# A change to a kernel

A Trainium2 kernel in Tile for eight cores. Each change is traced through the code before it is run; then its result is given, and at the end why.

## The reference

~~~python
import math
import jax, jax.numpy as jnp
from jax import lax
import numpy as np
D_MODEL = 2048
BATCH = 1
SEQ = 256
DEPTH = 2
N_HEADS = 8
N_KV_HEADS = 2
HEAD_DIM = 128
GQA_GROUP = N_HEADS // N_KV_HEADS
ATTN_WIDTH = N_HEADS * HEAD_DIM
KV_WIDTH = N_KV_HEADS * HEAD_DIM
Q_BLOCK = 128
ROPE_THETA = 10000.0
ROPE_PAIRS = HEAD_DIM // 4
N_FOURIER_GROUPS = 8
FOURIER_GROUP_CH = 128
FOURIER_WIDTH = N_FOURIER_GROUPS * FOURIER_GROUP_CH
OFF_Q = 0
OFF_K = OFF_Q + ATTN_WIDTH
OFF_V = OFF_K + KV_WIDTH
OFF_F = OFF_V + KV_WIDTH
OFF_GA = OFF_F + FOURIER_WIDTH
OFF_GF = OFF_GA + D_MODEL
IN_WIDTH = OFF_GF + D_MODEL
D_FF = 5632
CONV_W = 3
N_META = 16
GRID_W = 64
NORM_EPS = 1e-6
kernel_name = "hybrid_gqa_fourier_convffn_encoder"
def _rmsnorm(x, g):
    xf = x.astype(jnp.float32)
    y = xf * lax.rsqrt(jnp.mean(xf * xf, axis=-1, keepdims=True) + NORM_EPS)
    return (y * g.astype(jnp.float32)).astype(x.dtype)
def _rope_half(x, cos, sin):
    x1, x2 = jnp.split(x, 2, axis=-1)
    c = cos[:, None, :]
    s = sin[:, None, :]
    return jnp.concatenate([x1 * c - x2 * s, x1 * s + x2 * c], axis=-1)
def _rope_2d(x, cos_r, sin_r, cos_c, sin_c):
    half = HEAD_DIM // 2
    return jnp.concatenate([_rope_half(x[..., :half], cos_r, sin_r),
                            _rope_half(x[..., half:], cos_c, sin_c)], axis=-1)
def _attend_block(qb, k, v):
    scale = 1.0 / math.sqrt(HEAD_DIM)
    s = jnp.einsum('bqkgd,bskd->bkgqs', qb, k, preferred_element_type=jnp.float32) * scale
    p = jax.nn.softmax(s, axis=-1).astype(v.dtype)
    return jnp.einsum('bkgqs,bskd->bqkgd', p, v)
def _dwconv3_centred(u, w, b):
    up = jnp.pad(u, ((0, 0), (1, 1), (0, 0)))
    return up[:, :-2] * w[0] + up[:, 1:-1] * w[1] + up[:, 2:] * w[2] + b
def setup_float32(seed: int = 0) -> dict:
    key = jax.random.key(0)
    ks = jax.random.split(key, 16)
    f32 = jnp.float32
    n = lambda k, shape, fan_in: jax.random.normal(k, shape, f32) * (fan_in ** -0.5)
    return {
        "x": jax.random.normal(ks[0], (BATCH, SEQ, D_MODEL), f32),
        "meta_tokens": jax.random.normal(ks[1], (N_META, D_MODEL), f32),
        "norm_mix": 1.0 + 0.05 * jax.random.normal(ks[2], (DEPTH, D_MODEL), f32),
        "norm_ffn": 1.0 + 0.05 * jax.random.normal(ks[3], (DEPTH, D_MODEL), f32),
        "w_in": n(ks[4], (DEPTH, D_MODEL, IN_WIDTH), D_MODEL),
        "b_gate": 0.02 * jax.random.normal(ks[5], (DEPTH, 2 * D_MODEL), f32),
        "q_norm": 1.0 + 0.05 * jax.random.normal(ks[6], (DEPTH, HEAD_DIM), f32),
        "k_norm": 1.0 + 0.05 * jax.random.normal(ks[7], (DEPTH, HEAD_DIM), f32),
        "w_attn_br": n(ks[8], (DEPTH, ATTN_WIDTH, D_MODEL), ATTN_WIDTH),
        "w_four": n(ks[9], (DEPTH, FOURIER_WIDTH, D_MODEL), FOURIER_WIDTH),
        "w_out": n(ks[10], (DEPTH, D_MODEL, D_MODEL), D_MODEL),
        "w_up": n(ks[11], (DEPTH, D_MODEL, 2 * D_FF), D_MODEL),
        "w_conv": n(ks[12], (DEPTH, CONV_W, D_FF), CONV_W),
        "b_conv": 0.02 * jax.random.normal(ks[13], (DEPTH, D_FF), f32),
        "w_down": n(ks[14], (DEPTH, D_FF, D_MODEL), D_FF),
    }
def reference_float32(x, meta_tokens, norm_mix, norm_ffn, w_in, b_gate, q_norm, k_norm,
              w_attn_br, w_four, w_out, w_up, w_conv, b_conv, w_down):
    B, n_tok, D = x.shape
    ROWS = n_tok // GRID_W
    L = n_tok + N_META
    n_blocks = n_tok // Q_BLOCK
    f32 = jnp.float32
    rows = jnp.repeat(jnp.arange(ROWS, dtype=f32), GRID_W)
    cols = jnp.tile(jnp.arange(GRID_W, dtype=f32), ROWS)
    zeros_meta = jnp.zeros((N_META,), f32)
    pos_r = jnp.concatenate([zeros_meta, rows])
    pos_c = jnp.concatenate([zeros_meta, cols])
    inv_freq = 1.0 / (ROPE_THETA ** (jnp.arange(ROPE_PAIRS, dtype=f32) / ROPE_PAIRS))
    ang_r = pos_r[:, None] * inv_freq[None, :]
    ang_c = pos_c[:, None] * inv_freq[None, :]
    cos_r, sin_r = jnp.cos(ang_r).astype(x.dtype), jnp.sin(ang_r).astype(x.dtype)
    cos_c, sin_c = jnp.cos(ang_c).astype(x.dtype), jnp.sin(ang_c).astype(x.dtype)
    meta = jnp.broadcast_to(meta_tokens.astype(x.dtype)[None], (B, N_META, D))
    h_stream = jnp.concatenate([meta, x], axis=1)
    for i in range(DEPTH):
        h = _rmsnorm(h_stream, norm_mix[i])
        proj = h @ w_in[i]
        q = proj[..., OFF_Q:OFF_K].reshape(B, L, N_HEADS, HEAD_DIM)
        k = proj[..., OFF_K:OFF_V].reshape(B, L, N_KV_HEADS, HEAD_DIM)
        v = proj[..., OFF_V:OFF_F].reshape(B, L, N_KV_HEADS, HEAD_DIM)
        f = proj[..., OFF_F:OFF_GA]
        gates = proj[..., OFF_GA:] + b_gate[i]
        g_attn = jax.nn.sigmoid(gates[..., :D])
        g_four = jax.nn.sigmoid(gates[..., D:])
        q = _rope_2d(_rmsnorm(q, q_norm[i]), cos_r, sin_r, cos_c, sin_c)
        k = _rope_2d(_rmsnorm(k, k_norm[i]), cos_r, sin_r, cos_c, sin_c)
        q = q.reshape(B, L, N_KV_HEADS, GQA_GROUP, HEAD_DIM)
        o_meta = _attend_block(q[:, :N_META], k, v).reshape(B, N_META, ATTN_WIDTH)
        q_blocks = q[:, N_META:].reshape(B, n_blocks, Q_BLOCK, N_KV_HEADS, GQA_GROUP, HEAD_DIM)
        q_blocks = jnp.moveaxis(q_blocks, 1, 0)
        o_real = lax.map(lambda qb: _attend_block(qb, k, v), q_blocks)
        o_real = jnp.moveaxis(o_real, 0, 1).reshape(B, n_tok, ATTN_WIDTH)
        attn = jnp.concatenate([o_meta, o_real], axis=1)
        a_br = attn @ w_attn_br[i]
        fg = f.reshape(B, L, N_FOURIER_GROUPS, FOURIER_GROUP_CH).astype(jnp.float32)
        fr = jnp.fft.fft2(fg, axes=(1, 3), norm="ortho").real.astype(x.dtype)
        s_br = fr.reshape(B, L, FOURIER_WIDTH) @ w_four[i]
        merged = g_attn * a_br + g_four * s_br
        h_stream = h_stream + merged @ w_out[i]
        h2 = _rmsnorm(h_stream, norm_ffn[i])
        up = h2 @ w_up[i]
        u_gate = _dwconv3_centred(up[..., :D_FF], w_conv[i], b_conv[i])
        u_val = up[..., D_FF:]
        h_stream = h_stream + (jax.nn.silu(u_gate) * u_val) @ w_down[i]
    return h_stream[:, N_META:]
_drawn_inputs = setup_float32
def setup_float32(seed=0):
    import zlib
    import numpy as np
    out = dict(_drawn_inputs(seed))
    spreads = {}
    factors = {'b_gate': 8.0, 'q_norm': 8.0, 'k_norm': 8.0, 'b_conv': 4.121}
    for name, (base, spread) in spreads.items():
        noise = np.random.default_rng([zlib.crc32(name.encode()), seed]).standard_normal(out[name].shape)
        drawn = base * np.exp(spread * noise) if base else spread * noise
        out[name] = __import__('jax').numpy.asarray(drawn.astype(out[name].dtype))
    for name, factor in factors.items():
        out[name] = (out[name] * factor).astype(out[name].dtype)
    return out
def setup_inputs():
    return {k: jnp.asarray(v).astype(jnp.bfloat16) for k, v in setup_float32(0).items()}
def reference(**inputs):
    out = reference_float32(**{k: v.astype(jnp.float32) for k, v in inputs.items()})
    return jax.tree.map(lambda v: v.astype(jnp.bfloat16), out)
~~~

## The kernel

This version passes the check below. Parts that the changes do not touch are left out, as marked.

~~~python
from contextlib import ExitStack
# ... lines 2 to 7 stand in the diff
AF = mybir.ActivationFunctionType
OP = mybir.AluOpType
AX = mybir.AxisListType
E = mybir.EngineType
L = 272
D = 2048
EPS = 1e-6
ALL = ("core_a", "core_b", "hbm")
KT = [(0, 128), (128, 128), (256, 16)]
NMAX = 146
RNG = [
    dict(win=[(0, 146), (146, 272)], mid=[(0, 146), (146, 272)], out=[(0, 145), (145, 272)]),
    dict(win=[(0, 145), (145, 272)], mid=[(15, 145), (145, 272)], out=[(16, 144), (144, 272)]),
]
LOADS_IN_FLIGHT = 3
def input_shard_spec():
    return {
# ... lines 25 to 31 stand in the diff
    }
def _constants():
    rows = np.concatenate([np.zeros(16), np.repeat(np.arange(4), 64)])
# ... lines 35 to 42 left out
    cs = np.concatenate([np.cos(a), np.sin(a)], 1)
# ... lines 44 to 46 left out
    cl = np.zeros((128, 3, 2, L))
# ... lines 48 to 55 left out
    tail = cl[0:16, 2].reshape(16, -1).astype(np.float16)
# ... lines 57 to 59 left out
def kernel(tc, ins, outs):
    nc = tc.nc
    out = outs[0]
    sp, act, dve, pool, pe = nc.sync, nc.scalar, nc.vector, nc.gpsimd, nc.tensor
# ... lines 64 to 66 left out
    tail_d = nc.inline_tensor(tail_np, name="c_tail")
# ... lines 68 to 77 left out
    ):
# ... lines 79 to 81 left out
        def psum(name="b"):
            return pp.tile([128, 512], F32, name=name, tag="b")
        def grid(p, k, n):
            return p[:, 0:k * n].rearrange("p (k n) -> p k n", k=k)
# ... lines 86 to 92 stand in the diff
        vr0 = cp.tile([16, 128], BF, name="vr0")
        xm2 = sta.tile([128, 256], BF, name="xm2")
        act.dma_start(out=vr0[:], in_=ins["norm_mix"][0].rearrange("(k p) -> k p", p=128))
        sp.dma_start(out=xt[:, 0], in_=x[0, 0:128])
        act.dma_start(out=full[:], in_=full_d[:, :])
        act.dma_start(out=xm[:], in_=meta[:, :])
        sp.dma_start(out=xt[:, 1], in_=x[0, 128:256])
        act.dma_start(out=xm2[:], in_=meta[:, :].rearrange("t (c f) -> (t c) f", c=8))
# ... lines 101 to 112 stand in the diff
            loads.append(i)
        def cols(l, name, src, off, n, base=0, flight=LOADS_IN_FLIGHT):
            t = W[name]
# ... lines 116 to 120 left out
        wi, wu, wd = ins["w_in"], ins["w_up"], ins["w_down"]
        def load_in(l):
            first = l == 0
# ... lines 124 to 126 left out
            cols(l, "q", wi, pid * 128, 128, flight=fl)
            if first:
                sp.dma_start(out=rot[:], in_=rot_d[:, :])
            cols(l, "k", wi, (pid // 4) * 128 + 1024, 128, flight=fl)
            cols(l, "v", wi, (pid // 4) * 128 + 1280, 128, flight=fl)
# ... lines 132 to 138 stand in the diff
            cols(l, "wf", ins["w_four"], 0, 256, flight=fl)
            cols(l, "wa", ins["w_attn_br"], 0, 256, flight=fl)
            cols(l, "wo", ins["w_out"], 0, 256, flight=fl)
        def load_up(l, part):
            if part == 0:
                cols(l, "G0", wu, pid * 704, 256)
            else:
                cols(l, "GV", wu, pid * 704 + 256, 448)
# ... lines 147 to 156 stand in the diff
        load_down(0)
# ... lines 158 to 165 stand in the diff
        one32 = cp.tile([128, 128], F32, name="one32")
        epsb = cp.tile([128, 1], F32, name="epsb")
        dummy = cp.tile([128, 1], F32, name="dummy")
        ss = ap.tile([128, 3], F32, name="ss")
        pool.memset(epsb[:], EPS)
        pool.memset(oneb[:], 1.0)
        pool.memset(ones128[:], 1.0 / 128)
        pool.memset(one8[:], 1.0 / 2048)
# ... lines 174 to 182 stand in the diff
                pool.dma_start(out=vr1[r:r + 2, :],
                               in_=ins["b_gate"][l, bass.ds(pidp * 256 + 2048 * g, 256)].rearrange("(k p) -> k p", p=128))
# ... lines 185 to 190 left out
        pool.dma_start(out=xo, in_=x[0, :, bass.ds(pidp * 256, 256)].rearrange("(t p) c -> p t c", p=128))
        pool.dma_start(out=xmo, in_=meta[:, bass.ds(pidp * 256, 256)])
        cosT, sinT = rot[:, 0:L], rot[:, L:2 * L]
# ... lines 194 to 211 stand in the diff
                pe.matmul(p[:, (k % 4) * 128:(k % 4 + 1) * 128], xt[:, i, k * 128:(k + 1) * 128], idb[:], start=True,
                          stop=True)
            o = 16 + 128 * i
            if on_dve:
                dve.tensor_tensor(out=h0[:, 4 * kb:4 * kb + 4, o:o + 128], in0=grid(p, 4, 128),
# ... lines 217 to 223 left out
        p = psum("pm")
        for k in range(16):
            pe.matmul(p[:, k * 16:(k + 1) * 16], xm[:, k * 128:(k + 1) * 128], idb[:16, :16], start=True, stop=True)
        dve.tensor_tensor(out=h0[:, :, 0:16], in0=grid(p, 16, 16), in1=g0[:].unsqueeze(2).to_broadcast([128, 16, 16]),
                          op=OP.mult)
# ... lines 229 to 234 stand in the diff
        rp = ap.tile([128, L], F32, name="rp")
        rpi = ap.tile([128, L], F32, name="rpi")
        cc_ = ap.tile([128, L], F32, name="cc_")
# ... lines 238 to 274 left out
        hs = ap.tile([128, 2, L], F32, name="hs")
        gr = ap.tile([128, 2, L], F32, name="gr")
        st_pool.__exit__(None, None, None)
        lp = stack.enter_context(tc.sbuf_pool(name="late", bufs=1, reuse_waits="tile"))
        sets = [[ap.tile([128, 16 * NMAX], BF, name=f"set{i}{j}") for j in range(2)] for i in range(3)]
        ssr = [ap.tile([8, NMAX], F32, name=f"ssr{i}") for i in range(6)]
        AG = "R p f -> S p R f"
        groups = [list(range(8))]
        def slots(t, n, dt=BF, base=0):
            v = t[:] if dt == BF else t[:].bitcast(dt)
            return v[:, base:base + 8 * n].rearrange("p (r f) -> p r f", r=8)
        def f32t(name):
            return lp.tile([128, 2 * NMAX], F32, name=name, tag="f", bufs=6)
        def b16t(name, dt=BF):
            return lp.tile([128, 2 * NMAX], dt, name=name, tag="h", bufs=5)
        def v2(t, n):
            return t[:, 0:2 * n].rearrange("p (k n) -> p k n", k=2)
# ... lines 292 to 303 stand in the diff
        class Exchange:
            def __init__(self, cc):
                self.cc, self.n = cc, 0
            def sem(self):
                self.n += 1
                return self.cc.sems[self.n - 1]
            def send(self, dst, src, pattern=AG, kind="repeat", sem=None):
                s = sem or self.sem()
                self.cc.remote_dma_broadcast_einops(dst, src, remote_sem=s, **{kind: pattern})
                return s, dst
            def wait(self, token, *more):
                self.cc.wait_inc(token[0], 16 * (1 + len(more)), acquire=[token[1]] + [t[1] for t in more])
        def gains(gcol, rng):
            a, b = rng
            for j in range(2):
                pool.tensor_scalar(out=gr[:, j, a:b], in0=rp[:, a:b], scalar1=vec[:, gcol + j:gcol + j + 1], scalar2=None,
                                   op0=OP.mult)
        def norm_send(ex, rng, buf):
            a, b = rng
            n = b - a
            pay = b16t("pay", FH)
            sq = b16t("sq")
            dve.tensor_tensor(out=v2(pay, n), in0=hs[:, :, a:b], in1=gr[:, :, a:b], op=OP.mult)
            act.activation(out=v2(sq, n), in_=hs[:, :, a:b], func=AF.Square)
            s = ex.sem()
            t1 = ex.send(slots(buf, 2 * n, FH), pay[:, 0:2 * n], sem=s)
# ... lines 330 to 336 stand in the diff
            return stats
        def norm_recv(ex, rng, token):
            a, b = rng
            n = b - a
            ex.wait(token[0], token[1])
            p = psum("pss2")
            pe.matmul(p[:, 0:n], one8[:], token[2][:, 0:n], start=True, stop=True)
            done = act.activation(out=rp[:, a:b], in_=p[:, 0:n], func=AF.Abs_reciprocal_sqrt, bias=epsb[:])
            dve.tensor_tensor(out=cc_[:, a:b], in0=rp[:, a:b], in1=rpi[:, a:b], op=OP.mult)
            dve.scalar_tensor_tensor(out=rpi[:, a:b], in0=p[:, 0:n], scalar=EPS, in1=rp[:, a:b], op0=OP.add, op1=OP.mult)
            return done
        def mm16(dst, w, m0, rhs, mw=128):
            for k in range(16):
                pe.matmul(dst, w[:, k, m0:m0 + mw], rhs(k), start=k == 0, stop=k == 15)
        def layer(l, ex, hin, arrive):
            win, mid, outr = RNG[l]["win"], RNG[l]["mid"], RNG[l]["out"]
            def rotary():
                for i in range(2):
                    gq = vec[:, 8 + 2 * i + l:9 + 2 * i + l]
# ... lines 356 to 363 stand in the diff
                a, b = mid[h]
                n = b - a
                if j == 0:
                    gp_[name, h] = psum("pg")
                mm16(grid(gp_[name, h], 2, n)[:, j], W[name], j * 128, lambda k: hin(h, k, a - win[h][0], n))
# ... lines 369 to 378 left out
            def gate(name, h, j):
                gate_mm(name, h, j)
                if j == 1:
                    gate_out(name, h)
            wp_ = {}
            def proj(h, pair, j):
# ... lines 385 to 392 left out
                if j == 1 and pair == "qk":
                    t = f32t("tqk")
                    dve.tensor_tensor(out=v2(t, n), in0=grid(p, 2, n), in1=bc2(cc_, a, b), op=OP.mult)
                    sq = b16t("sqq")
                    act.activation(out=sq[:, 0:2 * n], in_=t[:, 0:2 * n], func=AF.Square)
                    t1 = f32t("t1")
                    pool.tensor_tensor(out=v2(t1, n), in0=v2(t, n), in1=rope[:, 0, :, a:b], op=OP.mult)
                    return t, sq, t1
            def qk_norm(h, state):
                a, b = win[h]
                n = b - a
                t, sq, t1 = state
                pr = psum("pqr")
                pe.matmul(pr[:, 0:2 * n], perm32, t[:, 0:2 * n], start=True, stop=True)
                ps = psum("pqs")
                pe.matmul(ps[:, 0:2 * n], ones128[:], sq[:, 0:2 * n], start=True, stop=True)
                rs = f32t("rsq")
                act.activation(out=rs[:, 0:2 * n], in_=ps[:, 0:2 * n], func=AF.Abs_reciprocal_sqrt, bias=epsb[:])
                t2 = f32t("t2")
# ... lines 412 to 435 stand in the diff
                return ex.send(slots(sets[1][0], L), fr[:, 0:L])
            def scores(h):
                a, b = mid[h]
                qt = [(o, min(128, b - o)) for o in range(a, b, 128)]
# ... lines 440 to 450 stand in the diff
                a, b = mid[h]
# ... lines 452 to 464 stand in the diff
            def values(h, e, base):
# ... lines 466 to 488 stand in the diff
                st = [proj(0, "qk", 1), proj(1, "qk", 1)]
                proj(0, "vf", 0)
                qk_norm(0, st[0])
# ... lines 492 to 540 stand in the diff
                a, b = mid[h]
                n = b - a
                p = psum("psb")
# ... lines 544 to 548 left out
            def branch_a(h, pf_):
                a, b = mid[h]
                n = b - a
                ex.wait(ta[h])
# ... lines 553 to 558 left out
                dve.scalar_tensor_tensor(out=ts[:, 0:2 * n], in0=th["gf", h][:, 0:2 * n], scalar=1.0, in1=pf_[:, 0:2 * n],
                                         op0=OP.add, op1=OP.mult)
                tt = f32t("tt")
                dve.scalar_tensor_tensor(out=tt[:, 0:2 * n], in0=th["ga", h][:, 0:2 * n], scalar=1.0, in1=p[:, 0:2 * n],
                                         op0=OP.add, op1=OP.mult)
                mg = b16t("mg")
                dve.tensor_tensor(out=mg[:, 0:2 * n], in0=tt[:, 0:2 * n], in1=ts[:, 0:2 * n], op=OP.add)
# ... lines 566 to 594 stand in the diff
                return lambda k: tcn[h][0][1][:, k // 2, (k % 2) * n:(k % 2) * n + n]
            def conv(h, i, pn, ys):
                oa, ob = outr[h]
                u = U[i // 2][:pn, i % 2]
                c = lambda t: cw[:pn, 3 * l + t, i:i + 1]
                y = v2(ys, ob - oa)[:pn, i % 2]
# ... lines 601 to 607 stand in the diff
                for j, (w, c) in enumerate(tiles):
                    mm16(grid(p, len(tiles), n)[:, j], W[w], c, pays(h))
                return grid(p, len(tiles), n)
            def up_gate(h, i, between=None):
# ... lines 612 to 628 left out
            def up_val(h, t, *tiles):
                a, b = mid[h]
                n = b - a
                oa, ob = outr[h]
                m = ob - oa
                v = up_mm(h, *tiles)
                k = len(tiles)
# ... lines 636 to 787 stand in the diff
~~~

## The check

Each version is built for the chip and then run in the instruction-level simulator with its race detector on. The run must end, and the outputs must be finite and agree with the reference within bounds. A version can fail by a data race, a semaphore race, a deadlock, NaN or inf, wrong values, a read of memory that it has not written, or a refusal by the build. The simulator fills memory that was never written with NaN and refuses most reads of bytes that still belong to an earlier tile. Tile gives a tile its slot at its first write; tiles of one tag take their slots in the order in which the code first writes them, while other ready work may be reordered; a deadlock over slots is found when the kernel is built. The race detector takes semaphore waits and drains, with what follows from them, as order. Queue order serves between TensorE's matmuls and transposes, except in the row-tile case below; on another engine it does not order a compute instruction's write after an earlier compute instruction's read, whatever the distance. It also counts as data races, when nothing orders them, two engines on one PSUM bank and 32-partition quadrant, reads included; two matmuls from different row tiles of one tiling mode into one bank and quadrant; and two Pool instructions in which different Q7 cores both read or both write the same 16 partitions, the cores being counted from each operand's start partition. A wait on an engine's compute instruction covers its earlier compute instructions. Most reads of SBUF or PSUM bytes last written under another tensor's name are refused, padding included.

## Change 1, to the kernel above

~~~diff
--- before.py
+++ after.py
@@ -2,6 +2,7 @@
 import numpy as np
 import concourse.bass as bass
 from concourse import mybir
+from concourse.masks import make_identity
 BF = mybir.dt.bfloat16
 FH = mybir.dt.float16
 F32 = mybir.dt.float32
@@ -25,7 +26,7 @@
         "w_attn_br": (None, None, ALL),
         "w_four": (None, None, ALL),
         "w_out": (None, None, ALL),
-        "w_down": (None, ALL, None),
+        "w_down": (None, None, ALL),
         "norm_ffn": (None, ALL),
         "w_conv": (None, None, ALL),
         "b_conv": (None, ALL),
@@ -86,7 +87,7 @@
         full = cp.tile([128, 272], F32, name="full")
         rot = cp.tile([128, 2 * L], FH, name="rot")
         dft = cp.tile([128, 256 + 4 * L], FH, name="dft")
-        tail = cp.tile([16, 2 * L], FH, name="tail")
+        tail = cp.tile([128, 2 * L], FH, name="tail")
         xt = sta.tile([128, 2, D], BF, name="xt")
         xm = sta.tile([16, D], BF, name="xm")
         x, meta = ins["x"], ins["meta_tokens"]
@@ -98,15 +99,17 @@
         act.dma_start(out=xm[:], in_=meta[:, :])
         sp.dma_start(out=xt[:, 1], in_=x[0, 128:256])
         act.dma_start(out=xm2[:], in_=meta[:, :].rearrange("t (c f) -> (t c) f", c=8))
+        idb = cp.tile([128, 128], BF, name="idb")
+        make_identity(nc, idb[:])
+        pool.memset(tail[:], 0.0)
         W = {n: wp.tile([128, k, c], BF, name=n) for n, k, c in (
             ("q", 16, 128), ("k", 16, 128), ("v", 16, 128), ("f", 16, 128), ("gf", 16, 256), ("ga", 16, 256),
             ("wf", 8, 256), ("wa", 8, 256), ("wo", 16, 256), ("G0", 16, 256), ("V0", 16, 256),
-            ("GV", 16, 896), ("d", 6, D))}
+            ("GV", 16, 896), ("d", 48, 256))}
         loads = []
-        gate_on = []
         def load(dst, src, flight=LOADS_IN_FLIGHT):
             i = sp.dma_start(out=dst, in_=src)
-            for dep in ([loads[-flight]] if len(loads) >= flight else []) + gate_on:
+            for dep in [loads[-flight]] if len(loads) >= flight else []:
                 tc.add_manual_dep(i.ins, dep.ins.name,
                                   mybir.DependencyInfo(mybir.DependencyClass.Sync, mybir.DependencyReason.DATA),
                                   reason="loads in flight")
@@ -132,7 +135,7 @@
             cols(l, "f", wi, pid * 128 + 1536, 128, flight=fl)
             if first:
                 sp.dma_start(out=dft[:], in_=dft_d[:, :])
-                sp.dma_start(out=tail[:], in_=tail_d[:, :])
+                sp.dma_start(out=tail[0:16, :], in_=tail_d[:, :])
             else:
                 cols(l, "gf", wi, pid * 256 + 4608, 256, flight=fl)
             cols(l, "ga", wi, pid * 256 + 2560, 256, flight=fl)
@@ -147,19 +150,15 @@
                 cols(l, "GV", wu, pid * 704 + 5632, 448, base=448)
                 cols(l, "V0", wu, pid * 704 + 448 + 5632, 256)
         def load_down(l):
-            for k in range(6):
-                n = 128 if k < 5 else 64
-                for c in range(0, D, 1024):
-                    load(W["d"][:n, k, c:c + 1024], wd[l, k * 128:k * 128 + n, c:c + 1024])
+            for r in range(8):
+                load(W["d"][:, 6 * r:6 * r + 5], wd[l, r * 704:r * 704 + 640].rearrange("(k p) c -> p k c", p=128))
+            load(W["d"][0:64, 5:48:6], wd[l].rearrange("(r x) c -> x r c", r=8)[640:704])
         load_in(0)
         load_up(0, 0)
         load_up(0, 1)
         load_down(0)
         id32, perm32 = full[:, 0:128], full[:, 128:256]
         idh = cp.tile([128, 128], FH, name="idh")
-        idb = cp.tile([128, 128], BF, name="idb")
-        dve.tensor_copy(out=idb[:], in_=id32)
-        dve.tensor_copy(out=idh[:], in_=id32)
         oneb = cp.tile([128, 128], BF, name="oneb")
         ones128 = cp.tile([128, 128], BF, name="ones128")
         one8 = cp.tile([8, 128], F32, name="one8")
@@ -174,9 +173,9 @@
         pool.memset(one32[:], 1.0)
         vr1 = cp.tile([18, 128], BF, name="vr1")
         vr2 = cp.tile([88, 64], BF, name="vr2")
-        AC = [ap.tile([128, 6, NMAX], BF, name=f"ac{i}") for i in range(2)]
-        xo = AC[0][:].rearrange("p k n -> p (k n)")[:, 0:512].rearrange("p (t c) -> p t c", t=2)
-        xmo = AC[1][:].rearrange("p k n -> p (k n)")[0:16, 0:256]
+        AC = [ap.tile([128, 6 * NMAX], BF, name=f"ac{i}") for i in range(2)]
+        xo = AC[0][:, 0:512].rearrange("p (t c) -> p t c", t=2)
+        xmo = AC[1][0:16, 0:256]
         for l in range(2):
             for g in range(2):
                 r = 4 * l + 2 * g
@@ -194,18 +193,17 @@
         cs = dft[:, 0:256]
         cl2 = dft[:, 256:].rearrange("p (t s n) -> p t s n", t=2, s=2)
         cl3 = tail[:].rearrange("p (s n) -> p s n", s=2)
-        cl = lambda i, s, n: cl2[:n, i, s] if i < 2 else cl3[:n, s]
+        cl = lambda i, s: cl2[:, i, s] if i < 2 else cl3[:, s]
         def preload(func):
             act.activation(out=dummy[:], in_=epsb[:], func=func)
         g0 = cp.tile([128, 16], F32, name="g0")
         psv = psum("psv")
         pe.matmul(psv[:, 0:16], vr0[:], idb[0:16, 0:16], start=True, stop=True)
         dve.tensor_copy(out=g0[:], in_=psv[:, 0:16])
+        dve.tensor_copy(out=idh[:], in_=idb[:])
         h0 = ap.tile([128, 16, L], FH, name="h0")
         junk = [sta.tile([128, D], BF, name=f"junk{i}") for i in range(2)]
         preload(AF.Square)
-        dve.scalar_tensor_tensor(out=junk[0][:], in0=xt[:, 0], scalar=1.0, in1=xt[:, 0], op0=OP.mult, op1=OP.mult,
-                                 accum_out=ss[:, 0:1])
         def turn(i, kb, on_dve):
             p = psum("pt")
             for k in range(4 * kb, 4 * kb + 4):
@@ -229,6 +227,8 @@
         for kb in range(4):
             turn(1, kb, kb > 0)
         XT = [(xt[:, 0], 128, 16, 0), (xt[:, 1], 128, 144, 1), (xm, 16, 0, 2)]
+        dve.scalar_tensor_tensor(out=junk[0][:], in0=xt[:, 0], scalar=1.0, in1=xt[:, 0], op0=OP.mult, op1=OP.mult,
+                                 accum_out=ss[:, 0:1])
         act.activation(out=junk[1][:], in_=xt[:, 1], func=AF.Square, accum_out=ss[:, 1:2])
         act.activation(out=junk[1][:, 0:256], in_=xm2[:], func=AF.Square, accum_out=ss[:, 2:3])
         preload(AF.Abs_reciprocal_sqrt)
@@ -292,12 +292,23 @@
         def bc2(t, a, b):
             return t[:, a:b].unsqueeze(1).to_broadcast([128, 2, b - a])
         U = [lp.tile([128, 2, L + 2], FH, name=f"U{i}") for i in range(3)]
-        def clear():
-            pool.memset(W["d"][64:128, 5], 0.0)
-            for i in range(2):
-                pool.memset(AC[i][64:128, 5], 0.0)
-            for i in range(3):
-                pool.memset(U[i][:], 0.0)
+        qk = lp.tile([128, 2, 384], FH, name="qk")
+        vf = lp.tile([128, 2, 384], BF, name="vf")
+        A = lp.tile([128, 3, 256], BF, name="A")
+        V = lp.tile([128, 3, 128], BF, name="V")
+        es_ = [lp.tile([128, 3, NMAX], FH, name=f"e{i}") for i in range(2)]
+        def clear(late):
+            if late:
+                pool.memset(W["d"][64:128, 5:48:6], 0.0)
+                for i in range(2):
+                    pool.memset(AC[i][64:128, 5 * 126:], 0.0)
+                for i in range(3):
+                    pool.memset(U[i][:], 0.0)
+            else:
+                pool.memset(qk[:, :, L:384], 0.0)
+                pool.memset(vf[:, :, L:384], 0.0)
+                for i in range(2):
+                    pool.memset(es_[i][:, 2], 0.0)
         vb = lp.tile([128, 6, L], BF, name="vb")
         rope = lp.tile([128, 2, 2, L], FH, name="rope")
         rt = [gr[:, i, 0:256] for i in range(2)]
@@ -330,7 +341,7 @@
             def stats(sbuf):
                 p = psum("pss")
                 for j in range(2):
-                    pe.matmul(p[0:1, 0:n], oneb[:, 0:1], v2(sq, n)[:, j], start=j == 0, stop=j == 1)
+                    pe.matmul(p[:, 0:n], oneb[:], v2(sq, n)[:, j], start=j == 0, stop=j == 1)
                 st = lp.tile([1, NMAX], F32, name="st", tag="st", bufs=2)
                 dve.tensor_copy(out=st[:, 0:n], in_=p[0:1, 0:n])
                 return t1, ex.send(sbuf[:, 0:n], st[:, 0:n], "R p f -> S (R p) f", sem=s), sbuf
@@ -356,8 +367,6 @@
                     pool.tensor_scalar(out=rope[:, 0, i], in0=cosT, scalar1=gq, scalar2=None, op0=OP.mult)
                     pool.tensor_scalar(out=rope[:, 1, i], in0=sinT, scalar1=gp[:, 2 * i + l:2 * i + l + 1], scalar2=None,
                                        op0=OP.mult)
-            qk = lp.tile([128, 2, L], FH, name="qk", tag="qk", bufs=1)
-            vf = lp.tile([128, 2, L], BF, name="vf", tag="vf", bufs=1)
             qf, kf = qk[:, 0], qk[:, 1]
             th, gp_ = {}, {}
             def gate_mm(name, h, j):
@@ -412,24 +421,22 @@
                 dve.tensor_tensor(out=v2(t2, n), in0=grid(pr, 2, n), in1=rope[:, 1, :, a:b], op=OP.mult)
                 dve.tensor_tensor(out=t2[:, 0:2 * n], in0=t1[:, 0:2 * n], in1=t2[:, 0:2 * n], op=OP.add)
                 dve.tensor_tensor(out=qk[:, :, a:b], in0=v2(t2, n), in1=v2(rs, n), op=OP.mult)
-            A = lp.tile([128, 3, 256], BF, name="A", tag="A", bufs=1)
-            V = lp.tile([128, 3, 128], BF, name="V", tag="V", bufs=1)
             def token_major():
                 pa = [psum("pa0"), psum("pa1")]
-                for i, (o, n) in enumerate(KT):
-                    pe.matmul(pa[i // 2][:n, (i % 2) * 256:(i % 2) * 256 + 256], vf[:, 1, o:o + n], cs, start=True, stop=True)
+                for i in range(3):
+                    pe.matmul(pa[i // 2][:, (i % 2) * 256:(i % 2) * 256 + 256], vf[:, 1, i * 128:(i + 1) * 128], cs, start=True,
+                              stop=True)
                 act.copy(out=A[:, 0:2].rearrange("p t c -> p (t c)"), in_=pa[0][:, 0:512])
-                act.copy(out=A[:16, 2], in_=pa[1][:16, 0:256])
+                act.copy(out=A[:, 2], in_=pa[1][:, 0:256])
                 pv = psum("pv")
-                for i, (o, n) in enumerate(KT):
-                    pe.matmul(pv[:n, i * 128:(i + 1) * 128], vf[:, 0, o:o + n], idb[:], start=True, stop=True)
-                act.copy(out=V[:, 0:2].rearrange("p t c -> p (t c)"), in_=pv[:, 0:256])
-                act.copy(out=V[:16, 2], in_=pv[:16, 256:384])
+                for i in range(3):
+                    pe.matmul(pv[:, i * 128:(i + 1) * 128], vf[:, 0, i * 128:(i + 1) * 128], idb[:], start=True, stop=True)
+                act.copy(out=V[:].rearrange("p t c -> p (t c)"), in_=pv[:, 0:384])
             def fourier():
                 pf = psum("pf")
-                for i, (o, n) in enumerate(KT):
+                for i in range(3):
                     for s in range(2):
-                        pe.matmul(pf[:, 0:L], A[:n, i, s * 128:(s + 1) * 128], cl(i, s, n), start=(i == 0 and s == 0),
+                        pe.matmul(pf[:, 0:L], A[:, i, s * 128:(s + 1) * 128], cl(i, s), start=(i == 0 and s == 0),
                                   stop=(i == 2 and s == 1))
                 fr = b16t("fr")
                 act.copy(out=fr[:, 0:L], in_=pf[:, 0:L])
@@ -440,11 +447,11 @@
                 dg = []
                 for o, m in qt:
                     p = psum("ps")
-                    pe.matmul(p[:m, 0:L], qf[:, o:o + m], kf, start=True, stop=True)
+                    pe.matmul(p[:, 0:L], qf[:, o:o + 128], kf[:, 0:L], start=True, stop=True)
                     mx = lp.tile([128, 1], F32, name="mx", tag="mx", bufs=4)
-                    dve.tensor_reduce(out=mx[:m], in_=p[:m, 0:L], axis=AX.X, op=OP.max)
+                    dve.tensor_reduce(out=mx[:], in_=p[:, 0:L], axis=AX.X, op=OP.max)
                     d = lp.tile([128, 128], FH, name="dgh", tag="dgh", bufs=4)
-                    dve.tensor_scalar(out=d[:m, :m], in0=idh[:m, :m], scalar1=mx[:m], scalar2=-1.0, op0=OP.mult, op1=OP.mult)
+                    dve.tensor_scalar(out=d[:, :m], in0=idh[:, :m], scalar1=mx[:], scalar2=-1.0, op0=OP.mult, op1=OP.mult)
                     dg.append(d)
                 return qt, dg
             def weights_T(h, state):
@@ -452,13 +459,12 @@
                 n = b - a
                 qt, dg = state
                 p01, p2 = psum("pst"), psum("pst2")
-                e = lp.tile([128, 3, NMAX], FH, name="e", tag="e", bufs=2)
-                for i, (o, m) in enumerate(KT):
-                    dst = grid(p01, 2, n)[:, i] if i < 2 else p2[:m, 0:n]
-                    pe.matmul(dst, kf[:, o:o + m], qf[:, a:b], start=True, stop=False)
+                e = es_[h]
+                for i in range(3):
+                    dst = grid(p01, 2, n)[:, i] if i < 2 else p2[:, 0:n]
+                    pe.matmul(dst, kf[:, i * 128:(i + 1) * 128], qf[:, a:b], start=True, stop=False)
                     for (o2, m2), d in zip(qt, dg):
-                        pe.matmul(dst[:, o2 - a:o2 - a + m2], oneb[:m2, :m], d[:m2, :m2], start=False,
-                                  stop=o2 == qt[-1][0])
+                        pe.matmul(dst[:, o2 - a:o2 - a + m2], oneb[:], d[:, :m2], start=False, stop=o2 == qt[-1][0])
                 act.activation(out=e[:, 0:2, 0:n], in_=grid(p01, 2, n), func=AF.Exp)
                 act.activation(out=e[:16, 2, 0:n], in_=p2[:16, 0:n], func=AF.Exp)
                 return e
@@ -466,23 +472,29 @@
                 a, b = mid[h]
                 n = b - a
                 po = psum("po")
-                for i, (o, m) in enumerate(KT):
-                    pe.matmul(grid(po, 2, n)[:, 1], oneb[:m, :], e[:m, i, 0:n], start=i == 0, stop=i == 2)
-                for i, (o, m) in enumerate(KT):
-                    pe.matmul(grid(po, 2, n)[:, 0], V[:m, i], e[:m, i, 0:n], start=i == 0, stop=i == 2)
+                for i in range(3):
+                    pe.matmul(grid(po, 2, n)[:, 1], oneb[:], e[:, i, 0:n], start=i == 0, stop=i == 2)
+                for i in range(3):
+                    pe.matmul(grid(po, 2, n)[:, 0], V[:, i], e[:, i, 0:n], start=i == 0, stop=i == 2)
                 rc = f32t("rc")
                 dve.reciprocal(out=rc[:, 0:n], in_=grid(po, 2, n)[:, 1])
                 at = b16t("at")
                 dve.tensor_tensor(out=at[:, 0:n], in0=grid(po, 2, n)[:, 0], in1=rc[:, 0:n], op=OP.mult)
                 return ex.send(slots(sets[1][1], n, base=base), at[:, 0:n])
+            units = lambda *gh: [(g, h, j) for g, h in gh for j in range(2)]
+            def fills(k):
+                for _ in range(min(k, len(fill))):
+                    gate(*fill.pop(0))
             if l == 0:
-                g00 = gate_mm("gf", 0, 0), gate_mm("gf", 0, 1)
+                gate_mm("gf", 0, 0)
+                gate_mm("gf", 0, 1)
                 first_scale()
                 gate_out("gf", 0)
                 gate("gf", 1, 0)
+                gate("gf", 1, 1)
                 rotated_gains()
                 rotary()
-                gate("gf", 1, 1)
+                clear(False)
                 preload(AF.Abs_reciprocal_sqrt)
                 proj(0, "qk", 0)
                 proj(1, "qk", 0)
@@ -492,49 +504,42 @@
                 proj(1, "vf", 0)
                 qk_norm(1, st[1])
                 preload(AF.Exp)
-                clear()
+                clear(True)
                 small_late()
                 proj(0, "vf", 1)
                 proj(1, "vf", 1)
-                fill = [("ga", h, j) for h in range(2) for j in range(2)]
+                fill = units(("ga", 0), ("ga", 1))
+                plan = (0, 1, 0, 1, 1, 1)
             else:
                 rotary()
                 arrive[0]()
                 proj(0, "qk", 0)
                 s0 = proj(0, "qk", 1)
+                arrive[1]()
                 proj(0, "vf", 0)
                 qk_norm(0, s0)
                 proj(0, "vf", 1)
-                arrive[1]()
-                preload(AF.Tanh)
-                gate("gf", 0, 0)
+                fill = units(("gf", 0), ("ga", 0), ("gf", 1), ("ga", 1))
+                gate_mm(*fill.pop(0))
                 arrive[2]()
-                gate("gf", 0, 1)
-                gate("ga", 0, 0)
-                gate("ga", 0, 1)
-                preload(AF.Abs_reciprocal_sqrt)
-                gate_on.append(arrive[3]())
-                load_up(1, 1)
                 proj(1, "qk", 0)
                 s1 = proj(1, "qk", 1)
                 proj(1, "vf", 0)
+                proj(1, "vf", 1)
                 qk_norm(1, s1)
                 preload(AF.Exp)
-                proj(1, "vf", 1)
-                fill = [(g, 1, j) for g in ("gf", "ga") for j in range(2)]
+                plan = (1, 1, 1, 1, 2, 1)
             token_major()
-            if l == 1:
-                gate(*fill.pop(0))
+            fills(plan[0])
             sc = [scores(0), scores(1)]
             tf = fourier()
             es = [weights_T(0, sc[0]), weights_T(1, sc[1])]
-            gate(*fill.pop(0))
+            fills(plan[1])
             n0 = mid[0][1] - mid[0][0]
             ta = [values(0, es[0], 0)]
-            if len(fill) > 2:
-                gate(*fill.pop(0))
+            fills(plan[2])
             ta.append(values(1, es[1], 8 * n0))
-            gate(*fill.pop(0))
+            fills(plan[3])
             ex.wait(tf)
             ts_ = {}
             def branch_f(h):
@@ -566,29 +571,25 @@
                 return ex.send(slots(sets[2][h], 2 * n), mg[:, 0:2 * n])
             pf0 = branch_f(0)
             tb = [branch_a(0, pf0)]
+            gains(12 + 2 * l, mid[0])
             pf1 = branch_f(1)
-            while fill:
-                gate(*fill.pop(0))
+            fills(plan[4])
+            def wo(h):
+                a, b = mid[h]
+                n = b - a
+                ex.wait(tb[h])
+                p = psum("pwo")
+                for j in range(2):
+                    mm16(grid(p, 2, n)[:, j], W["wo"], j * 128, lambda k: tb[h][1][:, k // 2, (k % 2) * n:(k % 2) * n + n])
+                dve.scalar_tensor_tensor(out=hs[:, :, a:b], in0=grid(p, 2, n), scalar=0.5, in1=hs[:, :, a:b],
+                                         op0=OP.mult, op1=OP.add)
+                return norm_send(ex, mid[h], sets[0][h])
+            c0 = wo(0)
+            fills(8)
             preload(AF.Abs_reciprocal_sqrt)
+            tcn = [c0(ssr[2 * l])]
             tb.append(branch_a(1, pf1))
-            for h in range(2):
-                gains(12 + 2 * l, mid[h])
-            def wo(h, j, p):
-                a, b = mid[h]
-                n = b - a
-                if j == 0:
-                    ex.wait(tb[h])
-                mm16(grid(p, 2, n)[:, j], W["wo"], j * 128, lambda k: tb[h][1][:, k // 2, (k % 2) * n:(k % 2) * n + n])
-                if j == 1:
-                    dve.scalar_tensor_tensor(out=hs[:, :, a:b], in0=grid(p, 2, n), scalar=0.5, in1=hs[:, :, a:b],
-                                             op0=OP.mult, op1=OP.add)
-                    return norm_send(ex, mid[h], sets[0][h])
-            p0, p1 = psum("pwo"), psum("pwo")
-            wo(0, 0, p0)
-            c0 = wo(0, 1, p0)
-            wo(1, 0, p1)
-            tcn = [c0(ssr[2 * l])]
-            c1 = wo(1, 1, p1)
+            gains(12 + 2 * l, mid[1])
             def pays(h):
                 a, b = mid[h]
                 n = b - a
@@ -601,7 +602,9 @@
                 act.activation(out=y, in_=u[:, oa + 1:ob + 1], func=AF.Identity, scale=c(1), bias=cw[:pn, 6 + l, i:i + 1])
                 dve.scalar_tensor_tensor(out=y, in0=u[:, oa:ob], scalar=c(0), in1=y, op0=OP.mult, op1=OP.add)
                 dve.scalar_tensor_tensor(out=y, in0=u[:, oa + 2:ob + 2], scalar=c(2), in1=y, op0=OP.mult, op1=OP.add)
-            zs = {}
+            zs, acs = {}, {}
+            hb = h0[:].bitcast(BF).rearrange("p k n -> p (k n)")
+            abuf = [[sets[1][0][:], sets[1][1][:], sets[2][0][:]], [sets[2][1][:], hb[:, 0:2176], hb[:, 2176:4352]]]
             def up_mm(h, *tiles):
                 n = mid[h][1] - mid[h][0]
                 p = psum("pup")
@@ -636,152 +639,105 @@
                 for lo, d0, t0 in ((0, 64, t), (64, 0, t + 1)):
                     dve.tensor_tensor(out=vb[d0:d0 + 64, t0:t0 + k, a:b], in0=v[lo:lo + 64],
                                       in1=cc_[lo:lo + 64, a:b].unsqueeze(1).to_broadcast([64, k, n]), op=OP.mult)
+                ac = AC[h][:, t * m:(t + 2) * m]
+                a2 = ac.rearrange("p (k n) -> p k n", k=2)
                 if k == 2:
-                    dve.tensor_tensor(out=AC[h][:, t:t + 2, 0:m], in0=v2(zs[h, t // 2], m), in1=vb[:, t:t + 2, oa:ob], op=OP.mult)
+                    dve.tensor_tensor(out=a2, in0=v2(zs[h, t // 2], m), in1=vb[:, t:t + 2, oa:ob], op=OP.mult)
                 else:
-                    for c, pn in ((t, 128), (t + 1, 64)):
-                        dve.tensor_tensor(out=AC[h][:pn, c, 0:m], in0=v2(zs[h, c // 2], m)[:pn, c % 2], in1=vb[:pn, c, oa:ob],
+                    for c, pn in ((0, 128), (1, 64)):
+                        dve.tensor_tensor(out=a2[:pn, c], in0=v2(zs[h, t // 2], m)[:pn, c], in1=vb[:pn, t + c, oa:ob],
                                           op=OP.mult)
-            def up_front(h, between=None):
+                if t == 0:
+                    acs[h] = (ex.sem(), [])
+                dst = abuf[h][t // 2][:, 0:16 * m].rearrange("p (r f) -> p r f", r=8)
+                acs[h][1].append(ex.send(dst, ac, sem=acs[h][0]))
+            def second_wo():
+                c1.append(wo(1))
+            def second_stats():
+                tcn.append(c1[0](ssr[2 * l + 1]))
+            def up(h, *between):
                 up_gate(h, 0)
-                if between:
-                    between()
                 up_gate(h, 1)
+                for f in between[0:1]:
+                    f()
                 up_gate(h, 2)
+                for f in between[1:2]:
+                    f()
                 up_val(h, 0, ("GV", 512), ("GV", 640))
-            def up_back(h):
                 up_val(h, 2, ("GV", 768), ("V0", 0))
                 up_val(h, 4, ("V0", 128))
-            def late_stats():
-                tcn.append(c1(ssr[2 * l + 1]))
-            def down(h, groups_, pay, first=False):
-                a, b = outr[h]
-                n = b - a
-                def mm(dst, S, j, ks):
-                    m0 = S * 256 + j * 128
-                    for k in ks:
-                        pe.matmul(dst, W["d"][:, k, m0:m0 + 128], AC[h][:, k, 0:n], start=k == 0, stop=k == 5)
-                def evac(S, j0, j1, p):
-                    dst = pay[:, (S * 2 + j0) * n:(S * 2 + j1) * n]
-                    if S % 2:
-                        act.copy(out=dst, in_=p[:, 0:(j1 - j0) * n])
-                    else:
-                        dve.tensor_copy(out=dst, in_=p[:, 0:(j1 - j0) * n])
-                groups_ = list(groups_)
-                if first:
-                    ps = {(S, j): psum("pd") for S in groups_[:2] for j in range(2)}
-                    for ks in ((0, 1, 2, 3), (4, 5)):
-                        for (S, j), p in ps.items():
-                            mm(p[:, 0:n], S, j, ks)
-                    for (S, j), p in ps.items():
-                        evac(S, j, j + 1, p)
-                    groups_ = groups_[2:]
-                for S in groups_:
-                    p = psum("pd")
-                    for j in range(2):
-                        mm(grid(p, 2, n)[:, j], S, j, range(6))
-                    evac(S, 0, 2, p)
-            def down_send(h, pay):
-                n = outr[h][1] - outr[h][0]
-                return ex.send(slots(sets[1][h], 2 * n), pay[:, 0:16 * n].rearrange("p (s f) -> p s f", s=8),
-                               "R p S f -> S p R f", "rearrange")
-            def down_sum(h, token):
-                a, b = outr[h]
-                n = b - a
-                ex.wait(token)
-                p = psum("psd")
-                for R in range(8):
-                    pe.matmul(p[:, 0:2 * n], idb[:], token[1][:, R, :], start=R == 0, stop=R == 7)
-                dve.tensor_tensor(out=hs[:, :, a:b], in0=grid(p, 2, n), in1=hs[:, :, a:b], op=OP.add)
-                return norm_send(ex, (a, b), sets[0][h])
-            pay_all = h0[:].bitcast(BF).rearrange("p k n -> p (k n)")
-            nd0 = outr[0][1] - outr[0][0]
-            pay0, pay1 = pay_all[:, 0:16 * nd0], pay_all[:, 16 * nd0:16 * L]
-            norm_recv(ex, mid[0], tcn[0])
-            preload(AF.Silu)
-            up_front(0, between=late_stats)
-            up_back(0)
-            preload(AF.Abs_reciprocal_sqrt)
-            done = norm_recv(ex, mid[1], tcn[1])
-            if l == 1:
-                gate_on[:] = [done]
-                load_down(1)
-            preload(AF.Silu)
-            up_front(1)
-            if l == 0:
-                for h in range(2):
-                    gains(16, outr[h])
-                down(0, list(range(8)), pay0)
-                t0 = down_send(0, pay0)
-                up_back(1)
-                preload(AF.Abs_reciprocal_sqrt)
-                down(1, [0, 1, 2, 3], pay1, first=True)
-                e0 = down_sum(0, t0)
-                down(1, [4, 5], pay1)
-                tk = [e0(ssr[4])]
-                down(1, [6, 7], pay1)
-                t1 = down_send(1, pay1)
-                return tk, lambda: down_sum(1, t1)
             def residual(h):
                 a, b = outr[h]
                 p = psum("prt")
                 for j in range(2):
                     pe.matmul(p[:, j * 128:(j + 1) * 128], hs[:, j, a:b], id32, start=True, stop=True)
                 dve.tensor_copy(out=rt[h], in_=p[:, 0:256])
-            def down_t(h, c0_, cn, pay):
-                per = 512 // cn
-                for s0_ in range(0, 8, per):
-                    p = psum("pdt")
-                    for k in range(6):
-                        rhs = W["d"][:, k].rearrange("p (s c) -> p s c", s=8)[:, s0_:s0_ + per, c0_:c0_ + cn]
-                        pe.matmul(grid(p, per, cn), AC[h][:, k, 0:128], rhs, start=k == 0, stop=k == 5)
-                    dst = pay[:, s0_ * cn:(s0_ + per) * cn]
-                    if (s0_ // per) % 2:
-                        act.copy(out=dst, in_=p[:, 0:per * cn])
-                    else:
-                        dve.tensor_copy(out=dst, in_=p[:, 0:per * cn])
-            def send_t(dst, pay, cn):
-                return ex.send(dst, pay.rearrange("p (s f) -> p s f", s=8), "R p S f -> S p R f", "rearrange")
-            def sum_t(h, c0_, cn, token, dst):
+            c1 = []
+            norm_recv(ex, mid[0], tcn[0])
+            preload(AF.Silu)
+            up(0, second_wo, second_stats)
+            preload(AF.Abs_reciprocal_sqrt)
+            norm_recv(ex, mid[1], tcn[1])
+            preload(AF.Silu)
+            if l == 1:
+                for h in range(2):
+                    residual(h)
+            else:
+                for h in range(2):
+                    gains(16, outr[h])
+            up(1)
+            preload(AF.Abs_reciprocal_sqrt)
+            def hidden(h, R, t):
+                m = outr[h][1] - outr[h][0]
+                return acs[h][1][t // 2][1][:, R, (t % 2) * m:(t % 2) * m + m]
+            KS = [(R, t) for t0 in (0, 2, 4) for R in range(8) for t in (t0, t0 + 1)]
+            if l == 0:
+                tk = []
+                for h, (a, b) in enumerate(outr):
+                    n = b - a
+                    ex.wait(*acs[h][1])
+                    p = psum("pd")
+                    for j in range(2):
+                        for i, (R, t) in enumerate(KS):
+                            pe.matmul(grid(p, 2, n)[:, j], W["d"][:, 6 * R + t, j * 128:(j + 1) * 128], hidden(h, R, t),
+                                      start=i == 0, stop=i == 47)
+                        if h == 1 and j == 0:
+                            tk.append(e0(ssr[4]))
+                    dve.tensor_tensor(out=hs[:, :, a:b], in0=grid(p, 2, n), in1=hs[:, :, a:b], op=OP.add)
+                    e0 = norm_send(ex, (a, b), sets[0][h])
+                return tk, e0
+            def down_t(h, c, cn, dst):
+                p = psum("pdt")
+                for i, (R, t) in enumerate(KS):
+                    pe.matmul(p[:, 0:cn], hidden(h, R, t), W["d"][:, 6 * R + t, c:c + cn], start=i == 0, stop=i == 47)
+                ot = b16t("ot")
+                dve.tensor_tensor(out=ot[:, 0:cn], in0=p[:, 0:cn], in1=rt[h][:, c:c + cn], op=OP.add)
+                return ex.send(dst, ot[:, 0:cn])
+            def store(h, c, cn, token):
                 ex.wait(token)
-                p = psum("pst_")
-                for R in range(8):
-                    pe.matmul(p[:, 0:cn], idb[:], token[1][:, R, :], start=R == 0, stop=R == 7)
-                ot = lp.tile([128, 256], BF, name="ot", tag="ot", bufs=2)
-                dve.tensor_tensor(out=ot[:, 0:cn], in0=p[:, 0:cn], in1=rt[h][:, c0_:c0_ + cn], op=OP.add)
-                return ex.send(dst, ot[:, 0:cn])
-            def store(h, c0_, cn, token):
-                ex.wait(token)
-                sp.dma_start(out=out[0, h * 128:(h + 1) * 128, :].rearrange("p (r c) -> p r c", r=8)[:, :, c0_:c0_ + cn],
+                sp.dma_start(out=out[0, h * 128:(h + 1) * 128, :].rearrange("p (r c) -> p r c", r=8)[:, :, c:c + cn],
                              in_=token[1])
-            residual(0)
-            residual(1)
-            down_t(0, 0, 256, pay_all[:, 0:2048])
-            t0 = send_t(slots(sets[1][0], 256), pay_all[:, 0:2048], 256)
-            up_back(1)
-            down_t(1, 0, 128, pay_all[:, 2048:3072])
-            t1 = send_t(slots(sets[1][1], 128), pay_all[:, 2048:3072], 128)
-            o0 = sum_t(0, 0, 256, t0, slots(sets[2][0], 256))
-            down_t(1, 128, 128, pay_all[:, 3072:4096])
-            t2 = send_t(slots(sets[1][1], 128, base=1024), pay_all[:, 3072:4096], 128)
+            ex.wait(*acs[0][1])
+            o0 = down_t(0, 0, 256, slots(sets[0][0], 256))
+            ex.wait(*acs[1][1])
+            o1 = down_t(1, 0, 128, slots(sets[0][1], 128))
             store(0, 0, 256, o0)
-            o1 = sum_t(1, 0, 128, t1, slots(sets[2][1], 128))
-            o2 = sum_t(1, 128, 128, t2, slots(sets[2][1], 128, base=1024))
+            o2 = down_t(1, 128, 128, slots(sets[0][1], 128, base=1024))
             store(1, 0, 128, o1)
             store(1, 128, 128, o2)
-        shared = [t[:] for i in range(3) for t in sets[i]] + [t[:] for t in ssr]
+        shared = [t[:] for i in range(3) for t in sets[i]] + [t[:] for t in ssr] + [h0[:]]
         with tc.collective(replica_groups=groups, shared_outs=shared, sems=26) as cc:
             ex = Exchange(cc)
             w0 = RNG[0]["win"]
             tk, last = layer(0, ex, lambda h, k, o, n: h0[:, k, w0[h][0] + o:w0[h][0] + o + n], None)
             load_in(1)
             load_up(1, 0)
+            load_up(1, 1)
+            load_down(1)
             def hin(h, k, o, n):
                 w = RNG[1]["win"][h][1] - RNG[1]["win"][h][0]
                 return tk[h][0][1][:, k // 2, (k % 2) * w + o:(k % 2) * w + o + n]
-            st = []
             arrive = [lambda: norm_recv(ex, RNG[1]["win"][0], tk[0]),
-                      lambda: st.append(last()),
-                      lambda: tk.append(st[0](ssr[5])),
+                      lambda: tk.append(last(ssr[5])),
                       lambda: norm_recv(ex, RNG[1]["win"][1], tk[1])]
             layer(1, ex, hin, arrive)
~~~

### Trace

1. The hunks in diff order.
 - Import: `make_identity`.
 - Shard spec: `w_down` is split by columns instead of rows.
 - `tail`: 128 partitions, Pool memset, DMA into `tail[0:16]`.
 - `idb`: filled by `make_identity`, and `idh` copied from it.
 - `W["d"]`: `[128, 48, 256]`, with new `load_down`; `gate_on` is gone.
 - `AC`: flat `[128, 876]`.
 - `cl`: loses its row count. The square of `xt[:, 0]` moves later.
 - `qk`, `vf`, `A`, `V`, `es_`: allocated once, with padding to 384 and `clear(False)`/`clear(True)`.
 - `stats`, `token_major`, `fourier`, `scores`, `weights_T`, `values`: full 128-row operands.
 - Fill plan, `wo`, `gains`: reordered.
 - FFN: the hidden activations are broadcast into `abuf` (sets and `h0`) and contracted whole on each core. Semaphores, `shared` and `arrive` change with it.

2. `W["d"]` bytes. Old: 6·2048·2 = 24576; new: 48·256·2 = 24576. For r=0, rows 0..639 go to slots 0..4; r=3: rows 2112..2751 to 18..22; r=7: rows 4928..5567 to 42..46. `5:48:6` gives 5, 11, …, 47, eight slots, matching `[640:704]` of shape `[64, 8, 256]`. Rows 64..127 of those slots come from `pool.memset(W["d"][64:128, 5:48:6], 0.0)`, and no load touches them. All bytes are written under that name.

3. Is the padded key tail defined? `qk[:, :, L:384]` and `vf[:, :, L:384]` are zeroed in `clear(False)`; `qk_norm` writes 0..271 of `qk`, and the projection lines for `vf` are left out, though the same windows were read before. `vf[:, 1, 256:384]` then gives `A[:, 2]` zero rows 16..127, against `tail` rows that are memset. `V[:, 2]` likewise. `e[:, 2]` is zero except rows 0..15, which Exp rewrites, so `oneb[:]` sums no false weights. No NaN enters.

4. `scores` reads `qf[:, o:o + 128]`. Layer 0: o=0; 128 (to 256); 146 (to 274). Layer 1: 15; 143 (to 271); 145 (to 273). All below 384, and both `qk_norm` calls precede. Does a foreign row's maximum leak? `d[:, :m]` is `idh[:, :m]` times a finite `mx`, so rows ≥ m are zero and a column of `oneb[:]` times `d` yields only its own −max. For the last block, m2=2 or 18, the same holds.

5. PSUM groups: `p01` opens group i=0 over its columns, completes it with the `d` products, then i=1 starts. The Trainium skill's PSUM page says a first matmul clears bits over the bank, not data, so the finished half survives. `pa`, `pv` use single matmuls. The layer-0 `pd` banks hold 2·145=290 and 2·127=254 columns; in each, j=0 finishes before j=1, and the `e0` statistics between them at h=1 use another tile.

6. `AC` padding. The memset starts at column 630. Layer 0 tile 5 is 725..869 (m=145) and 635..761 (m=127); layer 1 is 640..767. In layer 1, `AC[0]` rows 64..127 at 640..724 hold layer-0 tile 4 (580..724), not zero. Does that spoil the sum? The matching rows of `W["d"]` in slots 5, 11, … are zero and the stale values are finite bf16, so the products are zero. Every sent column is written before the send.

7. `abuf` sizes: h=0 needs 16·145=2320 of 2336. h=1 needs 16·127=2032 or 2048 of 2176 in each half of `hb`. `hidden(h, R, t)` takes `t // 2` for the send and `(t % 2) * m` inside the slot, matching `ac` of two tiles. `KS` has 3·8·2=48 products, each (R, t) once.

8. Semaphores. Layer 0 takes 1 (`tf`) + 2 (`ta`) + 2 (`tb`) + 2 (mid norms) + 2 (`acs`) + 2 (out norms) = 11; layer 1 takes 9 + 3 = 12. Total 23 of 26. Three sends share `acs[h][0]`; `ex.wait(*acs[h][1])` waits 16·3=48 once, the full count, so no partial count can pass it.

9. Buffer reuse. `sets[1][0]` was read by `branch_f` for both halves, `sets[1][1]` by `branch_a`, `sets[2][h]` by `wo(h)`; `up(0)` sends its hidden activations only to the first two and `sets[2][0]`, after `branch_a(1)` and `wo(0)`. `up(1)` uses `sets[2][1]` after `second_wo`. `h0` is read by layer-0 projections and gates, all written before `up(1)`. May a peer write `h0` while it is still read here? `h0[:]` joins `shared` like the reused sets, but these reads stand inside the collective, so the listing alone may not hold a peer's write off them. The handler's code is not printed; this is the least visible place, but no printed line shows a fault.

10. Layer 1 output: `sets[0][0]` takes 2048 columns after `pays(0)` is consumed, `sets[0][1]` two ranges of 1024 after `pays(1)`. `rt` aliases `gr`; `residual` runs after `second_wo` has read `gr`, and no later layer-1 `gains` writes it. `residual(1)` spans 144..271 and both `wo` updates precede.

11. Slots. `gate_mm("gf", 0, 0)` in layer 1 holds a bank over pss2, two projection tiles, pqr, pqs, pa0, pa1, pv: eight later tiles. Is that a cycle? In the old layer 1, a `pg` bank was held over three `ps`, one `pf`, four `pst`, also eight, and passed; slots come from those free, and the others are released without the gate. In `up(0)`, `sq` stays live across `up_gate(2)`; the `stats` matmul that releases it needs only a PSUM bank and does not depend on that gate's result. `up_gate` is left out, so its exact tag use is not counted.

12. Plans: layer 0 runs (0,1,0,1,1) then `fills(8)`; `ga` half 0 closes before `branch_a(0)`, half 1 before `branch_a(1)`. Layer 1 runs seven remaining units: gf0, ga0 by plan[2], gf1 and ga1's first by plan[4], the last in `fills(8)`. Every `th` exists when read. `arrive` has three entries, all called, `tk[1]` appended before use.

13. Space: `qk` and `vf` add 896 bytes; dropping `ot` frees 1024. `load_down(1)` without the gate writes after layer-0 readers, which Tile orders; the loads do not wait on layer 1.

14. Weighing: the riskiest new access is the remote write into `h0`, closed by the reads all preceding this core's second-half norm send, for which every peer waits in `norm_recv` before its `up(1)`. The stale `AC` rows are closed by the zero weight rows. No certain fault was found; the forecast is a pass, with residual doubt about left-out slot use.

Verdict before the run: it passes the check (chance of passing: 76 in 100).

### Result

The version passed the check.

## Why change 1 passed

A near version gave wrong values:

~~~text
AssertionError: relative error 2.380440e-01 > 2e-2
assert 0.23804395858485353 < 0.02
~~~

From that version to this one:

~~~diff
--- before.py
+++ after.py
@@ -100,4 +100,7 @@
         sp.dma_start(out=xt[:, 1], in_=x[0, 128:256])
         act.dma_start(out=xm2[:], in_=meta[:, :].rearrange("t (c f) -> (t c) f", c=8))
+        idb = cp.tile([128, 128], BF, name="idb")
+        make_identity(nc, idb[:])
+        pool.memset(tail[:], 0.0)
         W = {n: wp.tile([128, k, c], BF, name=n) for n, k, c in (
             ("q", 16, 128), ("k", 16, 128), ("v", 16, 128), ("f", 16, 128), ("gf", 16, 256), ("ga", 16, 256),
@@ -157,6 +160,4 @@
         id32, perm32 = full[:, 0:128], full[:, 128:256]
         idh = cp.tile([128, 128], FH, name="idh")
-        idb = cp.tile([128, 128], BF, name="idb")
-        make_identity(nc, idb[:])
         oneb = cp.tile([128, 128], BF, name="oneb")
         ones128 = cp.tile([128, 128], BF, name="ones128")
@@ -171,5 +172,4 @@
         pool.memset(one8[:], 1.0 / 2048)
         pool.memset(one32[:], 1.0)
-        pool.memset(tail[:], 0.0)
         vr1 = cp.tile([18, 128], BF, name="vr1")
         vr2 = cp.tile([88, 64], BF, name="vr2")
~~~

The easiest place to break is `tail`, which now has two writers. `pool.memset(tail[:], 0.0)` clears all 128 rows, and `sp.dma_start(out=tail[0:16, :], in_=tail_d[:, :])` inside `load_in(0)` puts the constants into rows 0..15. The ranges overlap, and Tile keeps overlapping writes in the order the code writes them, so the later one decides rows 0..15.

In the passing version the memset stands above the definition of `W`, hence before `load_in(0)`, and the constants land on zeroed rows. In the near version it stood after `pool.memset(one32[:], 1.0)`, below that call. The clear then ordered itself behind the load and zeroed the constants. `cl3`, and so `cl(2, s)`, was all zero, and `fourier()` lost the contribution of tokens 256..271 in both layers. Everything stayed finite, which fits the message `relative error 2.380440e-01 > 2e-2`.

The other moved lines, `idb` and `make_identity`, precede the first printed use of `idb` in both versions, so they are not the likely cause. The deciding rule is that Tile tracks overlapping writes to a tile and keeps them in program order; the message gives only the size of the error.

On a chip. No chip run of this version is shown, and a pass in the simulator leaves that open.

The trace in hindsight. The forecast was right. The step that should have decided it is step 3: "against `tail` rows that are memset" is true of rows 16..127, but the step never asks whether the clear precedes the load of rows 0..15. That order is what the near version broke, so the trace passed without closing the real risk. Recounts hold: 896 bytes for `qk` and `vf`, 23 of 26 semaphores, 48 products, eight later banks in step 11. Step 9 rested on the unprinted collective code and step 11 on the left-out `up_gate`; the pass settles the doubt of step 9 for the checker only, and that of step 11 outright, since a deadlock over slots is found when the kernel is built.

To carry over. When a change pads a constant tile with a full-tile memset and still loads part of it by DMA, find where each call actually runs, helper functions included, and confirm that the memset comes before the load.
